# A change to a kernel

A Trainium2 kernel in raw Bass for eight cores. Each change is traced through the code before it is run; then its result is given, and at the end why.

## The inputs

From the reference program:

~~~python
D_MODEL = 1024
BATCH = 8
SEQ = 4096
DEPTH = 1
HEAD_DIM = 64
DIL_PAIRS = ((128, 1), (512, 4), (2048, 16))
DIL_HEADS_PER_GROUP = 4
DIL_HEADS = DIL_HEADS_PER_GROUP * len(DIL_PAIRS)
DIL_WIDTH = DIL_HEADS * HEAD_DIM
DIL_OUT = DIL_HEADS_PER_GROUP * HEAD_DIM
DIL_QBLOCK = 64
NA_HEADS = 8
NA_WIDTH = NA_HEADS * HEAD_DIM
GRID_W = 64
NA_KH_MAX = 8
NA_KW = 16
NA_QC = 16
NA_KC = NA_QC + NA_KW
N_EXPERTS = 16
EC_CAPACITY_FACTOR = 2
EXPERT_FF = 1024
ROPE_THETA = 10000.0
EPS = 1e-6
SPLIT_SIZES = (DIL_WIDTH, DIL_WIDTH, DIL_WIDTH, NA_WIDTH, NA_WIDTH, NA_WIDTH, D_MODEL, D_MODEL)
IN_COLS = sum(SPLIT_SIZES)
SPLIT_POINTS = tuple(sum(SPLIT_SIZES[:i + 1]) for i in range(len(SPLIT_SIZES) - 1))
def setup_inputs(seed: int = 0) -> dict:
    key = jax.random.key(seed)
    ks = jax.random.split(key, 16)
    f32 = jnp.float32
    def nrm(k, shape, scale):
        return jax.random.normal(k, shape, f32) * scale
    def gain(k, shape):
        return 1.0 + 0.05 * jax.random.normal(k, shape, f32)
    L = DEPTH
    return {
        'x': nrm(ks[0], (BATCH, SEQ, D_MODEL), 1.0),
        'norm1_g': gain(ks[1], (L, D_MODEL)),
        'w_in': nrm(ks[2], (L, D_MODEL, IN_COLS), D_MODEL ** -0.5),
        'dil_q_norm_g': gain(ks[3], (L, HEAD_DIM)),
        'dil_k_norm_g': gain(ks[4], (L, HEAD_DIM)),
        'na_q_norm_g': gain(ks[5], (L, HEAD_DIM)),
        'na_k_norm_g': gain(ks[6], (L, HEAD_DIM)),
        'na_rpb': nrm(ks[7], (L, NA_HEADS, 2 * NA_KH_MAX - 1, 2 * NA_KW - 1), 0.1),
        'w_dil_branch': nrm(ks[8], (L, DIL_OUT, D_MODEL), DIL_OUT ** -0.5),
        'w_na_branch': nrm(ks[9], (L, NA_WIDTH, D_MODEL), NA_WIDTH ** -0.5),
        'w_out': nrm(ks[10], (L, D_MODEL, D_MODEL), D_MODEL ** -0.5),
        'norm2_g': gain(ks[11], (L, D_MODEL)),
        'w_router': nrm(ks[12], (L, D_MODEL, N_EXPERTS), D_MODEL ** -0.5),
        'w_gate': nrm(ks[13], (L, N_EXPERTS, D_MODEL, EXPERT_FF), D_MODEL ** -0.5),
        'w_up': nrm(ks[14], (L, N_EXPERTS, D_MODEL, EXPERT_FF), D_MODEL ** -0.5),
        'w_down': nrm(ks[15], (L, N_EXPERTS, EXPERT_FF, D_MODEL), EXPERT_FF ** -0.5),
    }
~~~

## The kernel

This version passes the check below. Parts that the changes do not touch are left out, as marked.

~~~python
import itertools
import numpy as np
from contextlib import ExitStack
import concourse.bass as bass
import concourse.mybir as mybir
from concourse.bass_utils import run_bass_kernel_spmd
F32 = mybir.dt.float32
BF16 = mybir.dt.bfloat16
I32 = mybir.dt.int32
U32 = mybir.dt.uint32
AF = mybir.ActivationFunctionType
ALU = mybir.AluOpType
AX = mybir.AxisListType
S = 4096
D = 1024
NT = 32
EPS = 1e-6
NE = 16
CAP = 512
N_BISECT = 28
NA_ROW0 = [0] + [8 * i - 3 for i in range(1, 8)]
NA_NROW = [12] + [15] * 6 + [11]
NA_COL0 = [0, 9, 25, 41]
NA_NCOL = [24, 31, 31, 23]
NA_VAR = [0] + [1] * 6 + [2]
NA_VOFF = {}
# ... lines 27 to 31 left out
NA_ECOLS = _o
C_IDENT, C_BONES, C_RMAT, C_ONES, C_TRIU = 0, 128, 256, 384, 512
C_DMASK = 640
C_IOTA = C_DMASK + 512
C_RESET = C_IOTA + 512
C_TOK = C_RESET + 512
C_B8 = C_TOK + 64
C_SUM4 = C_B8 + 128
C_TOTAL = C_SUM4 + 16
def host_consts():
    c = np.zeros((128, C_TOTAL), np.float32)
    p = np.arange(128)
    c[:, C_IDENT:C_IDENT + 128] = np.eye(128)
    c[:, C_BONES:C_BONES + 128] = ((p[:, None] // 64) == (p[None, :] // 64)) / 64.0
    R = np.zeros((128, 128), np.float32)
    for i in range(128):
        if i % 64 < 32:
            R[i + 32, i] = -1.0
        else:
            R[i - 32, i] = 1.0
    c[:, C_RMAT:C_RMAT + 128] = R
    c[:, C_ONES:C_ONES + 128] = 1.0
    c[:, C_TRIU:C_TRIU + 128] = (p[:, None] < p[None, :])
    pk = p[:, None]
    q2 = np.arange(512)[None, :] % 256
    c[:, C_DMASK:C_DMASK + 512] = (((q2 >= pk) & (q2 - pk <= 128)) - 1.0) * 30000.0
    c[:, C_IOTA:C_IOTA + 512] = np.arange(512)[None, :]
    rs = np.ones(512, np.float32)
    rs[0::32] = 0.0
    c[:, C_RESET:C_RESET + 512] = rs[None, :]
    tok = np.arange(32)[None, :] * 128 + p[:, None]
    c[:, C_TOK:C_TOK + 32] = tok // 64
    c[:, C_TOK + 32:C_TOK + 64] = tok % 64
    c[:, C_B8:C_B8 + 128] = (p[:, None] // 8) == (p[None, :] // 8)
    c[:, C_SUM4:C_SUM4 + 16] = (p[:, None] % 32) == np.arange(16)[None, :]
    inv = (10000.0 ** (-np.arange(32, dtype=np.float32) / 32)).astype(np.float32)
    pos = np.arange(S, dtype=np.float32)
    ang = (pos[:, None] * inv[None, :]).astype(np.float32)
    cos = np.cos(ang).astype(np.float32).T
    sin = np.sin(ang).astype(np.float32).T
    cosT = np.tile(cos, (4, 1))
    sinT = np.tile(sin, (4, 1))
    negm = np.zeros((128, NA_ECOLS), np.float32)
    dri = np.zeros((128, NA_ECOLS), np.int64)
    dci = np.zeros((128, NA_ECOLS), np.int64)
    for m in range(4):
        for v, i in enumerate((0, 1, 7)):
            nr, ncol = NA_NROW[i], NA_NCOL[m]
            o = NA_VOFF[(v, m)]
            kr = (8 * i + p // 16)[:, None]
            kc = (16 * m + p % 16)[:, None]
            q = np.arange(nr * ncol)
            r = (NA_ROW0[i] + q // ncol)[None, :]
            qc = (NA_COL0[m] + q % ncol)[None, :]
            rs_ = np.clip(r - 4, 0, 56)
            ws = np.clip(qc - 8, 0, 48)
            valid = (kr >= rs_) & (kr < rs_ + 8) & (kc >= ws) & (kc < ws + 16)
            negm[:, o:o + nr * ncol] = (valid - 1.0) * 3750.0
            dri[:, o:o + nr * ncol] = np.clip(kr - r + 7, 0, 14)
            dci[:, o:o + nr * ncol] = np.clip(kc - qc + 15, 0, 30)
    return c, np.ascontiguousarray(cosT), np.ascontiguousarray(sinT), negm, dri, dci
W_SEGS = [('va', 1536, 768), ('qa', 0, 768), ('ka', 768, 768), ('qn', 2304, 512), ('kn', 2816, 512),
          ('vn', 3328, 512), ('ga', 3840, 1024), ('gn', 4864, 1024)]
QK_ROW = {'qa': 0, 'ka': 768, 'qn': 1536, 'kn': 2048}
V_COL = {'va': 0, 'vn': 768}
SG_ROW = {'ga': 0, 'gn': 1024}
GV_COL = {'qa': 0, 'ka': 1, 'qn': 2, 'kn': 3}
CW = 256
PRE = [1, 2, 3, 4, 6, 7, 9, 10, 12, 14]
def build_program():
    nc = bass.Bass("TRN2", target_bir_lowering=False)
    def din(name, shape, dt=F32):
        return nc.dram_tensor(name, list(shape), dt, kind="ExternalInput").ap()
    def dscr(name, shape, dt):
        return nc.dram_tensor(name, list(shape), dt, kind="Internal").ap()
# ... lines 107 to 123 left out
    out_d = nc.dram_tensor("out", [S, D], F32, kind="ExternalOutput").ap()
# ... lines 125 to 130 left out
    def sbuf(es, name, shape, dtype):
        uid[0] += 1
        return es.enter_context(nc.sbuf_tensor("sb%d_%s" % (uid[0], name), list(shape), dtype))
    def psum(es, name, shape, dtype):
        uid[0] += 1
        return es.enter_context(nc.psum_tensor("ps%d_%s" % (uid[0], name), list(shape), dtype))
    def sring(es, name, n, shape, dtype):
        return [sbuf(es, "%s%d" % (name, i), shape, dtype) for i in range(n)]
    def pring(es, name, n, shape, dtype):
        return [psum(es, "%s%d" % (name, i), shape, dtype) for i in range(n)]
    with ExitStack() as es:
        def sem(name):
            return es.enter_context(nc.semaphore(name))
        def sems(name, n):
            return [sem("%s%d" % (name, i)) for i in range(n)]
        cst = sbuf(es, "cst", [128, C_TOTAL], F32)
# ... lines 147 to 155 left out
        ident_f = cst[:, C_IDENT:C_IDENT + 128]
# ... lines 157 to 162 left out
        GD = [1, 4, 16]
        def expert_piece(x, j):
            src = (wg_d, wu_d, wg_d, wu_d, wd_d, wd_d)[j]
            hf = (0, 0, 1, 1, 0, 1)[j]
            return src[x].rearrange("(c p) f -> p c f", p=128)[:, 4 * hf:4 * hf + 4, :]
        def convert(e, k):
            n, m, c = k // 24, k % 24 // 8, k % 8
            e.dma_start(out=wcv_d[n, m, :, c, :], in_=(wg_d, wu_d, wd_d)[m][PRE[n], c * 128:(c + 1) * 128, :]).then_inc(cv_st, 16)
        N_CONV = 24 * len(PRE)
        conv_at = iter(range(N_CONV))
        def convert_next(e, n):
            for k in itertools.islice(conv_at, n):
                convert(e, k)
        NSTG, NVST = 8, 8
# ... lines 177 to 247 left out
        NB = len(itemsB)
# ... lines 249 to 278 left out
        def v_slot(n, j):
            return nvs[n] if j % 4 == 3 else nvs[n] + 1
        def v_stage(n, j):
            return vst[v_slot(n, j) % NVST][:, j % 4, :]
        def v_free(e, n, j):
            k = v_slot(n, j)
            if k > NVST:
                e.wait_ge(vst_st[k % NVST], 16 * ((k - 1) // NVST))
        def stage(n, tb):
            return stg[npair[n] % NSTG][:, (tb % 2) * 512:(tb % 2) * 512 + 512]
        def stg_free(e, n, tb):
            if tb % 2 == 0 and nst[n] > 1:
                e.wait_ge(stg_st[npair[n] % NSTG], 16 * (nst[n] - 1))
        def psA_free(e, n):
            _, ci, kd, a, b = itemsB[n]
            if kd == 'v' and a % 2 == 0:
                e.wait_ge(b_vact, nv_act[n])
            elif kd == 'v':
                e.wait_ge(b_vdve, nv_dve[n])
            elif kd == 'g':
                e.wait_ge(b_sig, ng[n])
            else:
                e.wait_ge(b_nrm, nq[n])
        def load_wchunk(e, ci):
            nm, col0, off = chunks[ci]
            if ci >= 4:
                e.wait_ge(b_mm, chunk_end[ci - 4])
            e.dma_start(out=wbf[ci % 4][:],
                        in_=win_d[:, col0:col0 + CW].rearrange("(c p) n -> p c n", p=128)).then_inc(w_ld[ci % 4], 16)
        def load_x(e, t):
            if t >= 6:
                e.wait_ge(a_xn, t - 5)
            e.dma_start(out=xt[t % 6][:], in_=x_d[t * 128:(t + 1) * 128, :]).then_inc(a_xld[t % 6], 16)
# ... lines 312 to 325 left out
        def B_v_act(e, n, j):
            e.wait_ge(b_mm, n + 1)
            if j % 4 == 0:
                v_free(e, n, j)
            e.copy(out=v_stage(n, j), in_=psA[n % 3][:, 0:CW]).then_inc(b_vact, 1)
        def B_v_dve(e, n, j):
            e.wait_ge(b_mm, n + 1)
            if j % 4 == 1:
                v_free(e, n, j)
            e.tensor_copy(out=v_stage(n, j), in_=psA[n % 3][:, 0:CW]).then_inc(b_vdve, 1)
        def B_v_sp(e, n, j):
            nm, col0, off = chunks[itemsB[n][1]]
            vc = V_COL[nm] + off
            e.wait_ge(b_vact, nv_act[n])
            e.wait_ge(b_vdve, nv_dve[n])
            e.dma_start(out=v_d[(j - 3) * 128:(j + 1) * 128, vc:vc + CW].rearrange("(a p) c -> p a c", p=128),
                        in_=vst[nvs[n] % NVST][:]).then_inc(vst_st[nvs[n] % NVST], 16)
# ... lines 343 to 359 left out
        def va_items(s):
            return range(3 * (s - 4), 3 * (s - 4) + 3) if s >= 4 else ()
# ... lines 362 to 378 left out
        def AB_act(e):
            for t in range(3):
                A_norm_act(e, t)
            for s in range(NT + 4):
                if s + 3 < NT:
                    A_norm_act(e, s + 3)
                for n in va_items(s):
                    j = itemsB[n][3]
                    if j % 2 == 0:
                        B_v_act(e, n, j)
# ... lines 389 to 402 left out
        def AB_pool(e):
            for ci in range(4):
                load_wchunk(e, ci)
            for t in range(NT):
                k = t % 3
                e.wait_ge(a_rr, t + 1)
                if t >= 3:
                    e.wait_ge(a_tr, t - 2)
                e.tensor_scalar(out=xn[k][:], in0=xt[t % 6][:], scalar1=rr[t % 6][:, 0:1], scalar2=1.0,
                                op0=ALU.mult, op1=ALU.mult).then_inc(a_xn, 1)
            load_wchunk(e, 4)
            load_wchunk(e, 5)
# ... lines 415 to 564 left out
        def B_store(e, n, dst, r0, tb):
            k = npair[n] % NSTG
            e.dma_start(out=dst[r0:r0 + 128, (tb - 1) * 512:(tb + 1) * 512], in_=stg[k][:]).then_inc(stg_st[k], 16)
        def B_done(e):
            for k in range(NSTG):
                e.wait_ge(stg_st[k], 16 * c_st[k])
            for k in range(NVST):
                e.wait_ge(vst_st[k], 16 * ((c_vs + NVST - 1 - (k - 1) % NVST) // NVST))
# ... lines 573 to 602 left out
        NC_ = len(itemsC)
        end_c = {pi: max(n for n in range(NC_) if itemsC[n][0] == pi) + 1 for pi in range(6)}
        NWIN = 8 * 6
        def c_cols(n):
            pi, r, jj = itemsC[n]
            L = S // GD[pairs[pi][0]]
            return (64 if jj == 0 else 0), (448 if jj == L // 256 - 1 else 512)
        def c_pieces(n):
            pi, r, jj = itemsC[n]
            L = S // GD[pairs[pi][0]]
# ... lines 613 to 628 left out
        def C_load_V(e, g):
            d = GD[g]
            nblk = S // d // 128
            for r in range(d):
                e.dma_start(out=Vg[g % 2][:, r * nblk:(r + 1) * nblk, :],
                            in_=v_d[:, g * 256:(g + 1) * 256].rearrange("(j p r) c -> r p j c", p=128, r=d)[r]).then_inc(vg_ld[g % 2], 16)
        def C_load_pair(e, pi):
            g, hp = pairs[pi]
            k_ = pi % 2
            row = (4 * g + 2 * hp) * 64
            if pi >= 2:
                e.wait_ge(c_s, end_c[pi - 2])
            e.dma_start(out=qD[k_][:], in_=qkT_d[row:row + 128, :]).then_inc(qd_ld[k_], 16)
            e.dma_start(out=kD[k_][:], in_=qkT_d[768 + row:768 + row + 128, :]).then_inc(qd_ld[k_], 16)
        def C_sp(e):
            B_done(e)
            C_load_pair(e, 0)
            C_load_V(e, 0)
            C_load_pair(e, 1)
            C_load_V(e, 1)
            C_load_pair(e, 2)
            C_load_pair(e, 3)
            e.wait_ge(c_win, 16)
            C_load_V(e, 2)
            C_load_pair(e, 4)
            C_load_pair(e, 5)
        def C_pe(e):
            B_done(e)
            e.wait_ge(cstb_rdy, 2)
            for i in range(NC_ + 1):
                if i < NC_:
# ... lines 660 to 663 left out
                    L = S // d
# ... lines 665 to 707 left out
        def c_tokens(buf, win):
            g, w = pairs[win // 8][0], win % 8
            d = GD[g]
            if g == 0:
                return buf[:, w * 512:(w + 1) * 512]
            if g == 1:
                return buf.rearrange("p (u r) -> p r u", r=d)[:, w // 2, (w % 2) * 512:(w % 2) * 512 + 512]
            return buf.rearrange("p (u r) -> p r u", r=d)[:, 2 * w:2 * w + 2, :]
        def c_like(ap, win):
            return ap.rearrange("p (r u) -> p r u", r=2) if pairs[win // 8][0] == 2 else ap
# ... lines 718 to 768 left out
        def C_pool(e):
            for w in range(40):
                e.wait_ge(c_win, w + 4)
                convert_next(e, 1)
        def C_done(e):
            e.wait_ge(c_yT, 16)
        esDE = ExitStack()
        attnT = sbuf(esDE, "attnT", [128, 4, S], BF16)
        PA = sbuf(esDE, "PA", [128, 2, D], BF16)
        PB = sbuf(esDE, "PB", [128, 4, D], BF16)
# ... lines 779 to 806 left out
        NGD = 4 * 32
        NBLK = 4 * 9
        def na_low(i):
            return (0, 4, 0) if i == 0 else (0, 7, 1)
        def na_high(i):
            return (4, 8, 0) if i == 0 else ((7, 8, 0) if i < 7 else (7, 4, 0))
        def D_load_pair(e, hp):
            k_ = hp % 2
            if hp >= 2:
                e.wait_ge(d_s, 32 * (hp - 1))
            e.dma_start(out=q2[k_][:], in_=qkT_d[1536 + hp * 128:1536 + hp * 128 + 128, :]).then_inc(q2_ld[k_], 16)
            e.dma_start(out=k2[k_][:], in_=qkT_d[2048 + hp * 128:2048 + hp * 128 + 128, :]).then_inc(q2_ld[k_], 16)
        def D_sp(e):
            C_done(e)
            for hp in range(4):
                D_load_pair(e, hp)
        def D_load_bias(e, h):
            if h >= 4:
                e.wait_ge(d_s, 32 * (h // 2 - 1))
            e.dma_start(out=Eh[h % 4][:], in_=nabias_d[h]).then_inc(nb_ld[h % 4], 16)
# ... lines 827 to 899 left out
        def D_act(e):
# ... lines 901 to 906 left out
            for G in range(NGD + 3):
# ... lines 908 to 913 left out
                if n >= 0 and n % 4 == 0 and (n % 32) // 4 >= 1:
                    B = (n // 32) * 9 + (n % 32) // 4
# ... lines 916 to 945 left out
        WO = sbuf(esE, "WO", [128, 8, D], BF16)
# ... lines 947 to 992 left out
        NU = 4 * NT + 32
        def tile_at(u, off):
            t = (u - off) // 4
            return t if (u - off) % 4 == 0 and 0 <= t < NT else None
        def half_at(u, off):
            q = u - off
            return q if 0 <= q < 128 else None
# ... lines 1000 to 1017 left out
        def E_pool(e):
# ... lines 1019 to 1021 left out
            for u in range(NU):
                q = half_at(u, 2)
                if q is not None:
# ... lines 1025 to 1029 left out
                    e.tensor_tensor(out=mT[tb % 2][:, ob, hf * 256:(hf + 1) * 256], in0=m1[q % 2][:], in1=m2[q % 2][:],
                                    op=ALU.add).then_inc(e_mT, 1)
        def E_dve(e):
            e.wait_ge(d_att, NBLK)
            e.wait_ge(wr_ld, 32)
            for u in range(NU):
                t = tile_at(u, 24)
                if t is not None:
# ... lines 1038 to 1044 left out
                    e.scalar_tensor_tensor(out=h2f[t % 2][:], in0=x1[t % 2][:], scalar=rr2[k_][:, 0:1], in1=g2r[:],
                                           op0=ALU.mult, op1=ALU.mult).then_inc(e_h2f, 1)
                t = tile_at(u, 21)
                if t is not None:
# ... lines 1049 to 1053 left out
                    for ch in range(2):
                        csl = slice(ch * 512, (ch + 1) * 512)
                        e.wait_ge(e_px, 2 * t + ch + 1)
                        e.tensor_tensor(out=x1[t % 2][:, csl], in0=psX[ch][:], in1=xt2[t % 2][:, csl], op=ALU.add).then_inc(e_x1, 1)
                q = half_at(u, 1)
                if q is not None:
# ... lines 1060 to 1064 left out
                    if q >= 2:
                        e.wait_ge(e_mT, q - 1)
                    e.tensor_tensor(out=m1[q % 2][:], in0=psE[q % 2][:, 0:256], in1=sg[tb % 2][:, ob, hsl], op=ALU.mult).then_inc(e_m, 1)
                    e.tensor_tensor(out=m2[q % 2][:], in0=psE[q % 2][:, 256:512], in1=sg[tb % 2][:, 8 + ob, hsl], op=ALU.mult).then_inc(e_m, 1)
            e.wait_ge(e_lg, NT)
            e.tensor_copy(out=lg_all[:].rearrange("p t e -> p (t e)"), in_=lgp[:]).then_inc(e_lgc, 1)
        def E_pe(e):
# ... lines 1072 to 1074 left out
            for u in range(NU):
                t = tile_at(u, 32)
                if t is not None:
                    e.wait_ge(e_lS, t + 1)
                    e.matmul(lgp[:, t * NE:(t + 1) * NE], lhsT=lS[t % 2][:], rhs=cst[:, C_SUM4:C_SUM4 + 16],
                             start=True, stop=True).then_inc(e_lg, 1)
                t = tile_at(u, 30)
                if t is not None:
# ... lines 1083 to 1101 left out
                if t is not None:
# ... lines 1103 to 1106 left out
                    for ch in range(2):
                        if t >= 1:
                            e.wait_ge(e_x1, 2 * t - 1 + ch)
                        for c in range(8):
                            ins = e.matmul(psX[ch][:], lhsT=mT[tb % 2][:, c, a * 128:(a + 1) * 128],
# ... lines 1112 to 1127 left out
        def E_act(e):
            e.wait_ge(d_att, NBLK)
            def load_gates(tb):
                if tb >= 2:
                    e.wait_ge(e_m, 32 * (tb - 1))
                e.dma_start(out=sg[tb % 2][:],
                            in_=sgT_d[:, tb * 512:(tb + 1) * 512].rearrange("(o p) t -> p o t", p=128)).then_inc(sg_ld[tb % 2], 16)
            load_gates(0)
            load_gates(1)
            for u in range(NU):
# ... lines 1138 to 1157 left out
                if t is not None:
                    k_ = t % 3
                    e.wait_ge(e_x1, 2 * t + 2)
                    if t >= 1:
                        e.wait_ge(e_rs, t)
                    e.activation(out=junk2[:], in_=x1[t % 2][:], func=AF.Square, accum_out=ss2[k_][:]).then_inc(e_ss, 1)
                    e.wait_ge(e_ss, t + 1)
                    if t >= 3:
                        e.wait_ge(e_rr, t - 2)
                    e.activation(out=rs2[k_][:], in_=ss2[k_][:], func=AF.Sqrt, scale=1.0 / D, bias=EPS).then_inc(e_rs, 1)
                if u % 16 == 2 and 2 <= (u - 2) // 16 + 1 < 8:
                    load_gates((u - 2) // 16 + 1)
        def E_done(e):
            e.wait_ge(e_lgc, 1)
            for k in range(2):
                e.wait_ge(out_st[k], 16 * 16)
                e.wait_ge(h2_st[k], 16 * 16)
# ... lines 1175 to 1186 left out
        esF = ExitStack()
        mx = sbuf(esF, "mx", [128, NT], F32)
        sh = sbuf(esF, "sh", [128, NT, NE], F32)
        sm = sbuf(esF, "sm", [128, NT], F32)
        affT = sbuf(esF, "affT", [128, NE, NT], F32)
        affS = sbuf(esF, "affS", [128, 512], F32)
        ge = sbuf(esF, "ge", [128, 512], BF16)
        lo = sbuf(esF, "lo", [128, 1], F32)
        mid = sbuf(esF, "mid", [128, 1], F32)
        got = sbuf(esF, "got", [128, 1], F32)
        cntp = sbuf(esF, "cntp", [128, 1], F32)
        sel = sbuf(esF, "sel", [128, 512], F32)
        csum = sbuf(esF, "csum", [128, 512], F32)
        slot = sbuf(esF, "slot", [128, 512], F32)
        ltb = sbuf(esF, "ltb", [128, 512], F32)
        slotm = sbuf(esF, "slotm", [128, 512], F32)
        r1 = sbuf(esF, "r1", [128, 512], F32)
# ... lines 1204 to 1213 left out
        cpsb = psum(esG, "cpsb", [128, 512], F32)
        esG.close()
        totp, ppp, ccp, tpa = psG[0], psG[1], psG[2], psG[3]
        f_v = sem("f_v")
        f_exp = sem("f_exp")
        f_cnt = sem("f_cnt")
        f_tot = sem("f_tot")
        f_sel = sem("f_sel")
        f_pp = sem("f_pp")
        f_aff = sem("f_aff")
        f_ts = sem("f_ts")
        f_lo = sem("f_lo")
        f_pool = sem("f_pool")
        def F_dve(e):
            nv = [0]
            def step(ins):
                nv[0] += 1
                ins.then_inc(f_v, 1)
                e.wait_ge(f_v, nv[0])
            E_done(e)
            step(e.tensor_reduce(out=mx[:], in_=lg_all[:], axis=AX.X, op=ALU.max))
            step(e.tensor_tensor(out=sh[:], in0=lg_all[:], in1=mx[:, :, None].to_broadcast([128, NT, NE]), op=ALU.subtract))
            e.wait_ge(f_exp, 1)
            step(e.tensor_reduce(out=sm[:], in_=sh[:], axis=AX.X, op=ALU.add))
            step(e.reciprocal(out=sm[:], in_=sm[:]))
            e.tensor_tensor(out=affT[:].rearrange("p e i -> p i e"), in0=sh[:],
                            in1=sm[:, :, None].to_broadcast([128, NT, NE]), op=ALU.mult).then_inc(f_aff, 1)
            step(e.memset(lo[:], 0.0))
            step(e.memset(mid[:], 0.5))
            e.wait_ge(f_ts, 1)
            step(e.tensor_copy(out=affS[:], in_=tpa[:]))
            for itb in range(N_BISECT):
                e.tensor_scalar(out=ge[:], in0=affS[:], scalar1=mid[:, 0:1], scalar2=0.0, op0=ALU.is_ge, op1=ALU.add,
                                accum_out=cntp[:]).then_inc(f_cnt, 1)
                e.wait_ge(f_tot, itb + 1)
                step(e.scalar_tensor_tensor(out=got[:], in0=totp[:, 0:1], scalar=float(CAP), in1=mid[:], op0=ALU.is_ge, op1=ALU.mult))
                step(e.tensor_scalar(out=mid[:], in0=got[:], scalar1=lo[:, 0:1], scalar2=0.5 ** (itb + 2), op0=ALU.max, op1=ALU.add))
                e.tensor_tensor(out=lo[:], in0=lo[:], in1=got[:], op=ALU.max).then_inc(f_lo, 1)
                e.wait_ge(f_lo, itb + 1)
            e.wait_ge(f_ts, 2)
            e.tensor_tensor(out=sel[:].rearrange("p (e i) -> p e i", i=NT), in0=affT[:],
                            in1=tpa[:, 0:128].rearrange("p (e s) -> p e s", s=8)[:, :, 0:1].to_broadcast([128, NE, NT]),
                            op=ALU.is_ge).then_inc(f_sel, 1)
            e.wait_ge(f_pp, 1)
            step(e.tensor_tensor_scan(out=csum[:], data0=cst[:, C_RESET:C_RESET + 512], data1=ccp[:],
                                      initial=0.0, op0=ALU.mult, op1=ALU.add))
            step(e.tensor_tensor(out=slot[:], in0=csum[:], in1=ccp[:], op=ALU.subtract))
            e.wait_ge(f_pp, 2)
            step(e.tensor_tensor(out=slot[:], in0=slot[:], in1=ppp[:], op=ALU.add))
            step(e.scalar_tensor_tensor(out=ltb[:], in0=slot[:], scalar=float(CAP), in1=sel[:], op0=ALU.is_lt, op1=ALU.mult))
            step(e.scalar_tensor_tensor(out=slotm[:], in0=slot[:], scalar=1.0, in1=ltb[:], op0=ALU.add, op1=ALU.mult))
            step(e.tensor_scalar(out=sli[:], in0=slotm[:], scalar1=-1.0, scalar2=None, op0=ALU.add))
            step(e.tensor_scalar(out=shi[:], in0=sli[:], scalar1=2, scalar2=None, op0=ALU.arith_shift_right))
            step(e.tensor_copy(out=shb[:], in_=shi[:]))
            step(e.tensor_scalar(out=shi[:], in0=sli[:], scalar1=3, scalar2=None, op0=ALU.bitwise_and))
            step(e.tensor_copy(out=slb[:], in_=shi[:]))
            e.wait_ge(f_pool, 8)
        def F_act(e):
            e.wait_ge(f_v, 2)
            e.activation(out=sh[:], in_=sh[:], func=AF.Exp).then_inc(f_exp, 1)
        def F_pool(e):
            e.tensor_copy(out=iob[:], in_=cst[:, C_IOTA:C_IOTA + 128]).then_inc(f_pool, 1)
            e.tensor_copy(out=vals[:, :, :, 0], in_=cst[:, C_TOK:C_TOK + 32][:, None, :].to_broadcast([128, NE, NT])).then_inc(f_pool, 1)
            e.tensor_copy(out=vals[:, :, :, 1], in_=cst[:, C_TOK + 32:C_TOK + 64][:, None, :].to_broadcast([128, NE, NT])).then_inc(f_pool, 1)
            r1v = r1[:].rearrange("p (e i) -> p e i", i=NT)
            e.wait_ge(f_aff, 1)
            e.tensor_copy(out=vals[:, :, :, 2], in_=affT[:]).then_inc(f_pool, 1)
            e.wait_ge(f_pool, 4)
            e.tensor_tensor(out=r1v, in0=affT[:], in1=vals[:, :, :, 2], op=ALU.subtract).then_inc(f_pool, 1)
            e.wait_ge(f_pool, 5)
            e.tensor_copy(out=vals[:, :, :, 3], in_=r1v).then_inc(f_pool, 1)
            e.wait_ge(f_pool, 6)
            e.tensor_tensor(out=r1v, in0=r1v, in1=vals[:, :, :, 3], op=ALU.subtract).then_inc(f_pool, 1)
            e.wait_ge(f_pool, 7)
            e.tensor_copy(out=vals[:, :, :, 4], in_=r1v).then_inc(f_pool, 1)
        def F_pe(e):
            E_done(e)
            e.wait_ge(f_aff, 1)
            for q in range(4):
                ins = e.transpose(tpa[:, q * 128:(q + 1) * 128], affT[:].rearrange("p e (s q) -> p q (e s)", q=4)[:, q], ident_f)
            ins.then_inc(f_ts, 1)
            for itb in range(N_BISECT):
                e.wait_ge(f_cnt, itb + 1)
                e.matmul(totp[:, 0:1], lhsT=cst[:, C_B8:C_B8 + 128], rhs=cntp[:], start=True, stop=True).then_inc(f_tot, 1)
            e.wait_ge(f_lo, N_BISECT)
            e.transpose(tpa[:, 0:128], lo[:, 0:1].to_broadcast([128, 128]), ident_f).then_inc(f_ts, 1)
            e.wait_ge(f_sel, 1)
            e.matmul(ccp[:], lhsT=ones_f, rhs=sel[:], start=True, stop=True).then_inc(f_pp, 1)
            e.matmul(ppp[:], lhsT=triu_f, rhs=sel[:], start=True, stop=True).then_inc(f_pp, 1)
        wg_ld = sems("wg_ld", 4)
        wc_ld = sems("wc_ld", 2)
        xg_ld = sems("xg_ld", 2)
# ... lines 1306 to 1320 left out
        g_dn = sem("g_dn")
        g_y = sem("g_y")
        def G_compact_dve(e, x):
            k_ = x % 2
            esl = slice(x * NT, (x + 1) * NT)
            if x >= 1:
                e.wait_ge(g_cp, x)
            e.tensor_tensor(out=He[:], in0=iob[:, None, :].to_broadcast([128, NT, 128]),
                            in1=shb[:, esl, None].to_broadcast([128, NT, 128]), op=ALU.is_equal)
            e.tensor_tensor(out=Le[:], in0=iob[:, None, 0:4].to_broadcast([128, NT, 4]),
                            in1=slb[:, esl, None].to_broadcast([128, NT, 4]), op=ALU.is_equal).then_inc(g_le, 1)
            e.wait_ge(g_le, x + 1)
            e.tensor_tensor(out=LVe[:], in0=Le[:, :, :, None].to_broadcast([128, NT, 4, 5]),
                            in1=vals[:, x, :, None, :].to_broadcast([128, NT, 4, 5]), op=ALU.mult).then_inc(g_he, 1)
        def G_index_dve(e, x):
            k_ = x % 2
            c3 = csb[k_][:].rearrange("p (a b) -> p a b", b=5)
            e.wait_ge(g_cs, x + 1)
            e.scalar_tensor_tensor(out=idf[k_][:], in0=c3[:, :, 0], scalar=64.0, in1=c3[:, :, 1],
                                   op0=ALU.mult, op1=ALU.add).then_inc(g_id, 1)
            e.wait_ge(g_id, 2 * x + 1)
            e.tensor_copy(out=idx_all[:, x, :], in_=idf[k_][:]).then_inc(g_idx, 1)
            e.wait_ge(g_idx, x + 1)
            e.tensor_tensor(out=idf[k_][:], in0=c3[:, :, 2], in1=c3[:, :, 3], op=ALU.add).then_inc(g_id, 1)
            e.wait_ge(g_id, 2 * x + 2)
            e.tensor_tensor(out=gate_all[:, x, :], in0=c3[:, :, 4], in1=idf[k_][:], op=ALU.add).then_inc(g_gt, 1)
        def G_compact_pe(e, x):
            e.wait_ge(g_he, x + 1)
            if x >= 1:
                e.wait_ge(g_cs, x)
            for i in range(NT):
                ins = e.matmul(cpsb[:, 0:20], lhsT=He[:, i, :], rhs=LVe[:, i].rearrange("p a b -> p (a b)"),
                               start=(i == 0), stop=(i == NT - 1))
            ins.then_inc(g_cp, 1)
        def G_compact_act(e, x):
            e.wait_ge(g_cp, x + 1)
            if x >= 2:
                e.wait_ge(g_gt, x - 1)
            e.copy(out=csb[x % 2][:], in_=cpsb[:, 0:20]).then_inc(g_cs, 1)
        def G_load(e, x, j):
            k_ = x % 2
            m, hf = (0, 1, 0, 1, 2, 2)[j], (0, 0, 1, 1, 0, 1)[j]
            if x >= 2:
                if j < 4:
                    e.wait_ge(g_pu, 8 * (x - 1))
                else:
                    e.wait_ge(g_dn, 8 * (x - 1))
            buf = wdn[k_] if j >= 4 else wgu[2 * k_ + j % 2]
            dst = buf[:, 4 * hf:4 * hf + 4, :]
            if x in PRE:
                e.dma_start(out=dst, in_=wcv_d[PRE.index(x), m, :, 4 * hf:4 * hf + 4, :]).then_inc(wg_ld[2 * k_ + j // 4], 16)
            else:
                e.dma_start(out=dst, in_=expert_piece(x, j)).then_inc(wc_ld[j // 4], 16)
        def G_loaded(e, x, dn):
            n_ = 32 if dn else 64
            if x in PRE:
                e.wait_ge(wg_ld[2 * (x % 2) + dn], n_ * len([y for y in PRE if y <= x and y % 2 == x % 2]))
            else:
                e.wait_ge(wc_ld[dn], n_ * len([y for y in range(x + 1) if y not in PRE]))
        def G_gather(e, x):
            e.wait_ge(g_idx, x + 1)
            for sc in range(4):
                s_ = (4 * x + sc) % 8
                if x >= 2:
                    e.wait_ge(g_tr, 4 * (x - 2) + sc + 1)
                e.indirect_dma_start(out=xg[s_][:], out_offset=None, in_=h2_d,
                                     in_offset=bass.IndirectOffsetOnAxis(ap=idx_all[:, x, sc:sc + 1], axis=0)).then_inc(xg_ld[x % 2], 16)
        def G_scatter(e, x):
            e.wait_ge(g_y, 8 * (x + 1))
            if x >= 1:
                for sc in range(4):
                    e.wait_ge(sc_st[sc], 16 * x)
            for sc in range(4):
                e.indirect_dma_start(out=out_d, out_offset=bass.IndirectOffsetOnAxis(ap=idx_all[:, x, sc:sc + 1], axis=0),
                                     in_=yst[sc][:], in_offset=None, compute_op=ALU.add).then_inc(sc_st[sc], 16)
        def G_pool(e):
            E_done(e)
            for x in range(2):
                for j in range(6):
                    if x not in PRE:
                        G_load(e, x, j)
            F_pool(e)
            G_gather(e, 0)
            G_gather(e, 1)
            for x in range(NE):
                if x + 2 < NE:
                    G_gather(e, x + 2)
                    for j in range(6):
                        if x + 2 not in PRE:
                            G_load(e, x + 2, j)
                G_scatter(e, x)
        def G_tr_pe(e, x):
            for sc in range(4):
                s_ = (4 * x + sc) % 8
                i = 4 * x + sc
                if sc == 0:
                    e.wait_ge(xg_ld[x % 2], 64 * (x // 2 + 1))
                if i >= 2:
                    if i % 2 == 0:
                        e.wait_ge(g_xa, i // 2)
                    else:
                        e.wait_ge(g_xd, i // 2)
                for c in range(8):
                    ins = e.transpose(tpG[sc % 2][:, c, :], xg[s_][:, c * 128:(c + 1) * 128], ident_b)
                ins.then_inc(g_tr, 1)
        def bank_free(e, i):
            x, j = i // 24, i % 24
            if j >= 16:
                e.wait_ge(g_y, 8 * x + j - 15)
            elif j % 2 == 0:
                e.wait_ge(g_sa, 8 * x + j // 2 + 1)
            else:
                e.wait_ge(g_at, 8 * x + j // 2 + 1)
        def G_pe(e):
            G_compact_pe(e, 0)
            G_tr_pe(e, 0)
            G_compact_pe(e, 1)
            for x in range(NE):
                xT = xinT[x % 2]
                aT = actT[x % 2]
                k_ = x % 2
                if x + 2 < NE:
                    G_compact_pe(e, x + 2)
                e.wait_ge(g_xa, 2 * (x + 1))
                e.wait_ge(g_xd, 2 * (x + 1))
                G_loaded(e, x, 0)
                for fh in range(2):
                    for fc in range(4):
                        i = 24 * x + 8 * fh + 2 * fc
                        fsl = slice((4 * fh + fc) * 128, (4 * fh + fc + 1) * 128)
                        pa, pu = psG[i % 5], psG[(i + 1) % 5]
                        if i >= 5:
                            bank_free(e, i - 5)
                        for c in range(8):
                            ins = e.matmul(pa[:], lhsT=wgu[2 * k_][:, c, fsl], rhs=xT[:, c, :],
                                           start=(c == 0), stop=(c == 7))
                        ins.then_inc(g_pa, 1)
                        if i + 1 >= 5:
                            bank_free(e, i - 4)
                        for c in range(8):
                            ins = e.matmul(pu[:], lhsT=wgu[2 * k_ + 1][:, c, fsl], rhs=xT[:, c, :],
                                           start=(c == 0), stop=(c == 7))
                        ins.then_inc(g_pu, 1)
                if x + 1 < NE:
                    G_tr_pe(e, x + 1)
                e.wait_ge(g_at, 8 * (x + 1))
                G_loaded(e, x, 1)
                for ch in range(2):
                    for sc in range(4):
                        i = 24 * x + 16 + 4 * ch + sc
                        bank_free(e, i - 5)
                        for fc in range(8):
                            ins = e.matmul(psG[i % 5][:], lhsT=aT[:, fc, sc * 128:(sc + 1) * 128], rhs=wdn[k_][:, fc, ch * 512:(ch + 1) * 512],
                                           start=(fc == 0), stop=(fc == 7))
                        ins.then_inc(g_dn, 1)
        def G_act(e):
            def tr_copies(x):
                if x >= 2:
                    e.wait_ge(g_pu, 8 * (x - 1))
                for sc in (0, 2):
                    e.wait_ge(g_tr, 4 * x + sc + 1)
                    e.copy(out=xinT[x % 2][:, :, sc * 128:(sc + 1) * 128], in_=tpG[0][:]).then_inc(g_xa, 1)
            G_compact_act(e, 0)
            tr_copies(0)
            G_compact_act(e, 1)
            for x in range(NE):
                if x + 2 < NE:
                    G_compact_act(e, x + 2)
                for fh in range(2):
                    for fc in range(4):
                        q = 8 * x + 4 * fh + fc
                        i = 24 * x + 8 * fh + 2 * fc
                        e.wait_ge(g_pa, q + 1)
                        if q >= 3:
                            e.wait_ge(g_at, q - 2)
                        e.activation(out=sa[q % 3][:], in_=psG[i % 5][:], func=AF.Silu).then_inc(g_sa, 1)
                if x + 1 < NE:
                    tr_copies(x + 1)
                for ch in range(2):
                    for sc in range(4):
                        i = 24 * x + 16 + 4 * ch + sc
                        e.wait_ge(g_dn, 8 * x + 4 * ch + sc + 1)
                        if ch == 0:
                            if sc == 0:
                                e.wait_ge(g_gt, x + 1)
                            if x >= 1:
                                e.wait_ge(sc_st[sc], 16 * x)
                        e.activation(out=yst[sc][:, ch * 512:(ch + 1) * 512], in_=psG[i % 5][:], func=AF.Copy,
                                     scale=gate_all[:, x, sc:sc + 1]).then_inc(g_y, 1)
        def G_dve(e):
            def tr_copies(x):
                if x >= 2:
                    e.wait_ge(g_pu, 8 * (x - 1))
                for sc in (1, 3):
                    e.wait_ge(g_tr, 4 * x + sc + 1)
                    e.tensor_copy(out=xinT[x % 2][:, :, sc * 128:(sc + 1) * 128], in_=tpG[1][:]).then_inc(g_xd, 1)
            G_compact_dve(e, 0)
            G_index_dve(e, 0)
            G_compact_dve(e, 1)
            tr_copies(0)
            G_index_dve(e, 1)
            for x in range(NE):
                if x + 2 < NE:
                    G_compact_dve(e, x + 2)
                    G_index_dve(e, x + 2)
                if x >= 2:
                    e.wait_ge(g_dn, 8 * (x - 1))
                for fh in range(2):
                    for fc in range(4):
                        q = 8 * x + 4 * fh + fc
                        i = 24 * x + 8 * fh + 2 * fc + 1
                        e.wait_ge(g_pu, q + 1)
                        e.wait_ge(g_sa, q + 1)
                        e.tensor_tensor(out=actT[x % 2][:, 4 * fh + fc, :], in0=sa[q % 3][:], in1=psG[i % 5][:],
                                        op=ALU.mult).then_inc(g_at, 1)
                if x + 1 < NE:
                    tr_copies(x + 1)
        def G_sp(e):
            E_done(e)
            e.wait_ge(cv_st, 16 * N_CONV)
            for x in PRE:
                for j in range(6):
                    G_load(e, x, j)
            for sc in range(4):
                e.wait_ge(sc_st[sc], 16 * NE)
        with nc.Block() as block:
            @block.tensor
            def _(e):
                AB_pe(e)
                B_pe(e)
                C_pe(e)
                D_pe(e)
                E_pe(e)
                F_pe(e)
                G_pe(e)
            @block.scalar
            def _(e):
                AB_act(e)
                B_act(e)
                C_act(e)
                D_act(e)
                E_act(e)
                F_act(e)
                G_act(e)
            @block.vector
            def _(e):
                AB_dve(e)
                B_dve(e)
                C_dve(e)
                D_dve(e)
                E_dve(e)
                F_dve(e)
                G_dve(e)
            @block.gpsimd
            def _(e):
                AB_pool(e)
                B_pool(e)
                C_pool(e)
                D_pool(e)
                E_pool(e)
                G_pool(e)
            @block.sync
            def _(e):
                AB_sp(e)
                B_sp(e)
                C_sp(e)
                D_sp(e)
                E_sp(e)
                G_sp(e)
    return nc
_CACHE = {}
def kernel(x, norm1_g, w_in, dil_q_norm_g, dil_k_norm_g, na_q_norm_g, na_k_norm_g, na_rpb,
# ... lines 1593 to 1597 left out
    gv = f(np.stack([np.tile(np.asarray(g)[0], 2) for g in (dil_q_norm_g, dil_k_norm_g, na_q_norm_g, na_k_norm_g)], axis=1))
# ... lines 1599 to 1615 left out
~~~

## The check

Each version is built for the chip and then run in the instruction-level simulator with its race detector on. The run must end, and the outputs must be finite and agree with the reference within bounds. A version can fail by a data race, a semaphore race, a deadlock, NaN or inf, wrong values, a read of memory that it has not written, or a refusal by the build. The simulator fills memory that was never written with NaN and refuses most reads of bytes that still belong to an earlier tile.

## Change 1, to the kernel above

~~~diff
--- before.py
+++ after.py
@@ -17,7 +17,7 @@
 EPS = 1e-6
 NE = 16
 CAP = 512
-N_BISECT = 28
+N_ROUND = 14
 NA_ROW0 = [0] + [8 * i - 3 for i in range(1, 8)]
 NA_NROW = [12] + [15] * 6 + [11]
 NA_COL0 = [0, 9, 25, 41]
@@ -37,7 +37,8 @@
 C_TOK = C_RESET + 512
 C_B8 = C_TOK + 64
 C_SUM4 = C_B8 + 128
-C_TOTAL = C_SUM4 + 16
+C_B8N = C_SUM4 + 16
+C_TOTAL = C_B8N + 128
 def host_consts():
     c = np.zeros((128, C_TOTAL), np.float32)
     p = np.arange(128)
@@ -63,6 +64,7 @@
     c[:, C_TOK:C_TOK + 32] = tok // 64
     c[:, C_TOK + 32:C_TOK + 64] = tok % 64
     c[:, C_B8:C_B8 + 128] = (p[:, None] // 8) == (p[None, :] // 8)
+    c[:, C_B8N:C_B8N + 128] = -0.5 * c[:, C_B8:C_B8 + 128]
     c[:, C_SUM4:C_SUM4 + 16] = (p[:, None] % 32) == np.arange(16)[None, :]
     inv = (10000.0 ** (-np.arange(32, dtype=np.float32) / 32)).astype(np.float32)
     pos = np.arange(S, dtype=np.float32)
@@ -1190,11 +1192,12 @@
         sm = sbuf(esF, "sm", [128, NT], F32)
         affT = sbuf(esF, "affT", [128, NE, NT], F32)
         affS = sbuf(esF, "affS", [128, 512], F32)
-        ge = sbuf(esF, "ge", [128, 512], BF16)
-        lo = sbuf(esF, "lo", [128, 1], F32)
-        mid = sbuf(esF, "mid", [128, 1], F32)
-        got = sbuf(esF, "got", [128, 1], F32)
-        cntp = sbuf(esF, "cntp", [128, 1], F32)
+        ge = sring(esF, "ge", 2, [128, 512], BF16)
+        gea = sbuf(esF, "gea", [128, 512], BF16)
+        mid = sbuf(esF, "mid", [128, 3], F32)
+        got = sring(esF, "got", 2, [128, 4], F32)
+        cntp = sbuf(esF, "cntp", [128, 2], F32)
+        cnta = sbuf(esF, "cnta", [128, 1], F32)
         sel = sbuf(esF, "sel", [128, 512], F32)
         csum = sbuf(esF, "csum", [128, 512], F32)
         slot = sbuf(esF, "slot", [128, 512], F32)
@@ -1217,11 +1220,14 @@
         f_v = sem("f_v")
         f_exp = sem("f_exp")
         f_cnt = sem("f_cnt")
+        f_cnta = sem("f_cnta")
+        f_mid = sem("f_mid")
         f_tot = sem("f_tot")
         f_sel = sem("f_sel")
         f_pp = sem("f_pp")
         f_aff = sem("f_aff")
         f_ts = sem("f_ts")
+        f_as = sem("f_as")
         f_lo = sem("f_lo")
         f_pool = sem("f_pool")
         def F_dve(e):
@@ -1238,18 +1244,26 @@
             step(e.reciprocal(out=sm[:], in_=sm[:]))
             e.tensor_tensor(out=affT[:].rearrange("p e i -> p i e"), in0=sh[:],
                             in1=sm[:, :, None].to_broadcast([128, NT, NE]), op=ALU.mult).then_inc(f_aff, 1)
-            step(e.memset(lo[:], 0.0))
-            step(e.memset(mid[:], 0.5))
+            base = cst[:, C_IOTA + 1:C_IOTA + 4]
+            step(e.memset(got[0][:], 0.0))
+            e.tensor_scalar(out=mid[:], in0=base, scalar1=0.25, scalar2=None, op0=ALU.mult).then_inc(f_mid, 1)
+            e.wait_ge(f_mid, 1)
             e.wait_ge(f_ts, 1)
-            step(e.tensor_copy(out=affS[:], in_=tpa[:]))
-            for itb in range(N_BISECT):
-                e.tensor_scalar(out=ge[:], in0=affS[:], scalar1=mid[:, 0:1], scalar2=0.0, op0=ALU.is_ge, op1=ALU.add,
-                                accum_out=cntp[:]).then_inc(f_cnt, 1)
-                e.wait_ge(f_tot, itb + 1)
-                step(e.scalar_tensor_tensor(out=got[:], in0=totp[:, 0:1], scalar=float(CAP), in1=mid[:], op0=ALU.is_ge, op1=ALU.mult))
-                step(e.tensor_scalar(out=mid[:], in0=got[:], scalar1=lo[:, 0:1], scalar2=0.5 ** (itb + 2), op0=ALU.max, op1=ALU.add))
-                e.tensor_tensor(out=lo[:], in0=lo[:], in1=got[:], op=ALU.max).then_inc(f_lo, 1)
-                e.wait_ge(f_lo, itb + 1)
+            e.tensor_copy(out=affS[:], in_=tpa[:]).then_inc(f_as, 1)
+            e.wait_ge(f_as, 1)
+            for r in range(N_ROUND):
+                g0, g1_ = got[r % 2], got[(r + 1) % 2]
+                for k in range(2):
+                    e.tensor_scalar(out=ge[k][:], in0=affS[:], scalar1=mid[:, k:k + 1], scalar2=0.0, op0=ALU.is_ge, op1=ALU.add,
+                                    accum_out=cntp[:, k:k + 1]).then_inc(f_cnt, 1)
+                e.wait_ge(f_tot, r + 1)
+                step(e.scalar_tensor_tensor(out=g0[:, 0:3], in0=totp[:, 0:3], scalar=float(CAP), in1=mid[:], op0=ALU.is_ge, op1=ALU.mult))
+                e.tensor_reduce(out=g1_[:, 3:4], in_=g0[:], axis=AX.X, op=ALU.max).then_inc(f_lo, 1)
+                e.wait_ge(f_lo, r + 1)
+                if r + 1 < N_ROUND:
+                    e.scalar_tensor_tensor(out=mid[:], in0=base, scalar=0.25 ** (r + 2), in1=g1_[:, 3:4].to_broadcast([128, 3]),
+                                           op0=ALU.mult, op1=ALU.add).then_inc(f_mid, 1)
+                    e.wait_ge(f_mid, r + 2)
             e.wait_ge(f_ts, 2)
             e.tensor_tensor(out=sel[:].rearrange("p (e i) -> p e i", i=NT), in0=affT[:],
                             in1=tpa[:, 0:128].rearrange("p (e s) -> p e s", s=8)[:, :, 0:1].to_broadcast([128, NE, NT]),
@@ -1271,6 +1285,12 @@
         def F_act(e):
             e.wait_ge(f_v, 2)
             e.activation(out=sh[:], in_=sh[:], func=AF.Exp).then_inc(f_exp, 1)
+            e.wait_ge(f_as, 1)
+            for r in range(N_ROUND):
+                e.wait_ge(f_mid, r + 1)
+                if r:
+                    e.wait_ge(f_tot, r)
+                e.activation(out=gea[:], in_=affS[:], func=AF.Sign, scale=-1.0, bias=mid[:, 2:3], accum_out=cnta[:]).then_inc(f_cnta, 1)
         def F_pool(e):
             e.tensor_copy(out=iob[:], in_=cst[:, C_IOTA:C_IOTA + 128]).then_inc(f_pool, 1)
             e.tensor_copy(out=vals[:, :, :, 0], in_=cst[:, C_TOK:C_TOK + 32][:, None, :].to_broadcast([128, NE, NT])).then_inc(f_pool, 1)
@@ -1292,11 +1312,16 @@
             for q in range(4):
                 ins = e.transpose(tpa[:, q * 128:(q + 1) * 128], affT[:].rearrange("p e (s q) -> p q (e s)", q=4)[:, q], ident_f)
             ins.then_inc(f_ts, 1)
-            for itb in range(N_BISECT):
-                e.wait_ge(f_cnt, itb + 1)
-                e.matmul(totp[:, 0:1], lhsT=cst[:, C_B8:C_B8 + 128], rhs=cntp[:], start=True, stop=True).then_inc(f_tot, 1)
-            e.wait_ge(f_lo, N_BISECT)
-            e.transpose(tpa[:, 0:128], lo[:, 0:1].to_broadcast([128, 128]), ident_f).then_inc(f_ts, 1)
+            for r in range(N_ROUND):
+                if r:
+                    e.wait_ge(f_lo, r)
+                e.matmul(totp[:, 2:3], lhsT=cst[:, C_B8:C_B8 + 128], rhs=cst[:, C_IOTA + 256:C_IOTA + 257], start=True, stop=False)
+                e.wait_ge(f_cnta, r + 1)
+                e.matmul(totp[:, 2:3], lhsT=cst[:, C_B8N:C_B8N + 128], rhs=cnta[:], start=False, stop=True)
+                e.wait_ge(f_cnt, 2 * (r + 1))
+                e.matmul(totp[:, 0:2], lhsT=cst[:, C_B8:C_B8 + 128], rhs=cntp[:], start=True, stop=True).then_inc(f_tot, 1)
+            e.wait_ge(f_lo, N_ROUND)
+            e.transpose(tpa[:, 0:128], got[N_ROUND % 2][:, 3:4].to_broadcast([128, 128]), ident_f).then_inc(f_ts, 1)
             e.wait_ge(f_sel, 1)
             e.matmul(ccp[:], lhsT=ones_f, rhs=sel[:], start=True, stop=True).then_inc(f_pp, 1)
             e.matmul(ppp[:], lhsT=triu_f, rhs=sel[:], start=True, stop=True).then_inc(f_pp, 1)
@@ -1386,11 +1411,11 @@
                 e.indirect_dma_start(out=xg[s_][:], out_offset=None, in_=h2_d,
                                      in_offset=bass.IndirectOffsetOnAxis(ap=idx_all[:, x, sc:sc + 1], axis=0)).then_inc(xg_ld[x % 2], 16)
         def G_scatter(e, x):
-            e.wait_ge(g_y, 8 * (x + 1))
             if x >= 1:
                 for sc in range(4):
                     e.wait_ge(sc_st[sc], 16 * x)
             for sc in range(4):
+                e.wait_ge(g_y, 8 * x + 2 * sc + 2)
                 e.indirect_dma_start(out=out_d, out_offset=bass.IndirectOffsetOnAxis(ap=idx_all[:, x, sc:sc + 1], axis=0),
                                      in_=yst[sc][:], in_offset=None, compute_op=ALU.add).then_inc(sc_st[sc], 16)
         def G_pool(e):
@@ -1405,10 +1430,13 @@
             for x in range(NE):
                 if x + 2 < NE:
                     G_gather(e, x + 2)
-                    for j in range(6):
+                    for j in range(4):
                         if x + 2 not in PRE:
                             G_load(e, x + 2, j)
                 G_scatter(e, x)
+                if x + 2 < NE and x + 2 not in PRE:
+                    for j in range(4, 6):
+                        G_load(e, x + 2, j)
         def G_tr_pe(e, x):
             for sc in range(4):
                 s_ = (4 * x + sc) % 8
@@ -1433,14 +1461,12 @@
                 e.wait_ge(g_at, 8 * x + j // 2 + 1)
         def G_pe(e):
             G_compact_pe(e, 0)
+            G_compact_pe(e, 1)
             G_tr_pe(e, 0)
-            G_compact_pe(e, 1)
             for x in range(NE):
                 xT = xinT[x % 2]
                 aT = actT[x % 2]
                 k_ = x % 2
-                if x + 2 < NE:
-                    G_compact_pe(e, x + 2)
                 e.wait_ge(g_xa, 2 * (x + 1))
                 e.wait_ge(g_xd, 2 * (x + 1))
                 G_loaded(e, x, 0)
@@ -1461,13 +1487,15 @@
                             ins = e.matmul(pu[:], lhsT=wgu[2 * k_ + 1][:, c, fsl], rhs=xT[:, c, :],
                                            start=(c == 0), stop=(c == 7))
                         ins.then_inc(g_pu, 1)
+                    if fh == 0 and x + 2 < NE:
+                        G_compact_pe(e, x + 2)
                 if x + 1 < NE:
                     G_tr_pe(e, x + 1)
                 e.wait_ge(g_at, 8 * (x + 1))
                 G_loaded(e, x, 1)
-                for ch in range(2):
-                    for sc in range(4):
-                        i = 24 * x + 16 + 4 * ch + sc
+                for sc in range(4):
+                    for ch in range(2):
+                        i = 24 * x + 16 + 2 * sc + ch
                         bank_free(e, i - 5)
                         for fc in range(8):
                             ins = e.matmul(psG[i % 5][:], lhsT=aT[:, fc, sc * 128:(sc + 1) * 128], rhs=wdn[k_][:, fc, ch * 512:(ch + 1) * 512],
@@ -1481,12 +1509,12 @@
                     e.wait_ge(g_tr, 4 * x + sc + 1)
                     e.copy(out=xinT[x % 2][:, :, sc * 128:(sc + 1) * 128], in_=tpG[0][:]).then_inc(g_xa, 1)
             G_compact_act(e, 0)
+            G_compact_act(e, 1)
             tr_copies(0)
-            G_compact_act(e, 1)
             for x in range(NE):
-                if x + 2 < NE:
-                    G_compact_act(e, x + 2)
                 for fh in range(2):
+                    if fh == 1 and x + 2 < NE:
+                        G_compact_act(e, x + 2)
                     for fc in range(4):
                         q = 8 * x + 4 * fh + fc
                         i = 24 * x + 8 * fh + 2 * fc
@@ -1496,10 +1524,10 @@
                         e.activation(out=sa[q % 3][:], in_=psG[i % 5][:], func=AF.Silu).then_inc(g_sa, 1)
                 if x + 1 < NE:
                     tr_copies(x + 1)
-                for ch in range(2):
-                    for sc in range(4):
-                        i = 24 * x + 16 + 4 * ch + sc
-                        e.wait_ge(g_dn, 8 * x + 4 * ch + sc + 1)
+                for sc in range(4):
+                    for ch in range(2):
+                        i = 24 * x + 16 + 2 * sc + ch
+                        e.wait_ge(g_dn, 8 * x + 2 * sc + ch + 1)
                         if ch == 0:
                             if sc == 0:
                                 e.wait_ge(g_gt, x + 1)
@@ -1517,15 +1545,17 @@
             G_compact_dve(e, 0)
             G_index_dve(e, 0)
             G_compact_dve(e, 1)
+            G_index_dve(e, 1)
+            G_compact_dve(e, 2)
             tr_copies(0)
-            G_index_dve(e, 1)
             for x in range(NE):
-                if x + 2 < NE:
+                if x >= 1 and x + 2 < NE:
                     G_compact_dve(e, x + 2)
-                    G_index_dve(e, x + 2)
                 if x >= 2:
                     e.wait_ge(g_dn, 8 * (x - 1))
                 for fh in range(2):
+                    if fh == 1 and x + 2 < NE:
+                        G_index_dve(e, x + 2)
                     for fc in range(4):
                         q = 8 * x + 4 * fh + fc
                         i = 24 * x + 8 * fh + 2 * fc + 1
~~~

### Trace

1. The diff, in order.
- Constants: `N_BISECT = 28` becomes `N_ROUND = 14`; `C_B8N` adds 128 columns to `cst` holding -0.5 times the block-of-8 matrix.
- Buffers: `ge` and `got` become rings of 2; `gea` and `cnta` are new; `mid` is [128,3], `cntp` [128,2]; `lo` goes.
- Semaphores: `f_cnta`, `f_mid`, `f_as` are new.
- F_dve: a four-way search with three thresholds per round; F_act counts the third; F_pe sums into `totp[:, 0:3]` (psG[0]) and transposes `got[N_ROUND % 2][:, 3:4]`.
- G_scatter: one `g_y` wait per `sc`. G_pool: loads 4 and 5 of expert x+2 follow scatter x.
- G_pe, G_act: compaction of x+2 moves between the `fh` halves; G_dve: the index of x+2 moves there; the down phase iterates `sc` outside `ch`.

2. Constants. Is `C_B8N` written under that name and inside `cst`? host_consts fills it right after C_B8, and C_TOTAL covers it. The DMA of `cst` is in lines left out, but `cst` has C_TOTAL columns. `C_IOTA + 1..3` holds 1, 2, 3 and `C_IOTA + 256` holds 256.

3. Third count. Is it the same number? affS holds 8 partitions of 512 per expert, 4096 values. Sign(mid - a) sums to L - G, with L below and G above. The matrix products give 8 * 256 - 0.5 * (L - G) = 2048 - 0.5 * (L - G) = G when nothing ties, because L + G = 4096. A tie counts a half, which shifts only a comparison at an exact equality. All sums are small multiples of 0.5 and exact in fp32.

4. The search by hand. Round 0: mid = .25, .5, .75; got[0] is memset to 0. `g0[:, 0:3]` takes the thresholds whose count reaches 512; the reduction of four columns writes got[1][:,3]. `mid = base * 0.25**2 + lo`: sixteenths above lo. Round 1: got[1][:,0:3] is written and column 3 was written in round 0, so no unwritten column is read; the result goes to got[0][:,3]. Round 13: g0 = got[1], result in got[0][:,3]. PE reads `got[14 % 2]` = got[0]. Resolution is 4^-14 = 2^-28, as 28 halvings gave. Counts are monotone, so the maximum is right.

5. DVE hazards in F. Can `mid` be rewritten while ACT reads it? The rewrite follows `f_tot` r+1; PE issues that matmul after `f_cnta` r+1, which ACT raises on completing its read. `cntp` in round r+1 is written after the same f_tot, hence after PE's read. The two `ge[k]` writes of successive rounds are separated by PE's wait `f_cnt, 2 * (r + 1)`. got: the product is a `step`, the reduction waits f_lo, the mid update waits f_mid. All same-engine read-after-writes therefore have a semaphore; the Trainium skill's Vector page says that DRAIN alone does not make them safe.

6. ACT in F. `affS` is read after `f_as` 1. In round r >= 1 it waits `f_tot` r before rewriting `cnta` and `gea`; f_tot r follows PE's read of cnta. The bias is a [128,1] SBUF pointer, and Sign is among the functions in the skill's precision table. The accumulator overwrites per instruction, the form `ss2` already relies on without a clear.

7. PSUM accumulation. Does `start=True` on `totp[:, 0:2]` spoil column 2? Column 2's group is start/stop=False, then start=False/stop=True, with only a wait between and no other matmul to psG[0]. The next start=True clears bits over the bank, not data, per the Trainium skill's PSUM page, and no later matmul of that round accumulates onto column 2. DVE then reads three columns after f_tot, raised by the last matmul; matmuls complete in program order. The next round's start on column 2 sets a fresh value.

8. Early PE write. The column-2 matmul of round r >= 1 waits `f_lo` r, which follows DVE's `step` reading totp, so the bank is quiet. In round 0 it runs after `E_done` and `f_aff`; f_aff follows f_exp, so DVE and ACT are beyond phase E and any earlier tile in that bank. DVE may be copying tpa (psG[3]) then, another bank.

9. Operands. The product has one PSUM input, totp; mid is SBUF at partition 0. base and the broadcast got column both start at partition 0. Growth is about 2.6 KiB; the total cannot be formed from the printed lines.

10. Prologue order. DVE: compact 0, index 0, compact 1, index 1, compact 2, copies 0. PE: compact 0, compact 1, transposes 0. ACT: compact 0, compact 1, copies 0. PE compact 1 needs g_he 2 and g_cs 1; DVE compact 1 needs g_cp 1; index 1 needs g_cs 2, from ACT compact 1 after g_cp 2; DVE compact 2 needs g_cp 2. PE transposes 0 need gather 0, which needs g_idx 1. No cycle.

11. Steady state, could gather x+2 before scatter x block? Take x = 1. Pool waits g_idx 4: DVE index 3 at fh 1, needing g_cs 4 from ACT at fh 1, needing g_cp 4 from PE after fh 0, needing g_he 4 from DVE compact 3 at the start of x = 1, needing g_cp 3 (PE during x = 0). PE's fh 0 bank waits need ACT's sa and DVE's products of fh 0, issued before ACT's compaction wait and DVE's index wait at fh 1, and g_y of expert 0. Those do not need Pool's gather 3. ACT's yst writes of x = 1 need scatter 0, earlier on Pool. The chain ends. At x = 14, 15 the guards skip.

12. Reuse in compaction. `He`, `Le`, `LVe` are rewritten after `g_cp, x`. `cpsb` is rewritten after `g_cs, x`. ACT's csb write for x+2 waits g_gt x+1, so index x has finished with csb and idf[x%2].

13. Down phase. i = 24x+16+2sc+ch gives ordinals 0..7 in PE and in ACT alike; `g_dn` 8x+2sc+ch+1 matches, and bank_free's `8 * x + j - 15` counts that same ordinal. Scatter sc waits 8x+2sc+2, both halves of yst[sc]: 2, 4, 6, 8 for x = 0. Both yst halves of the next expert follow `sc_st[sc]` 16x at ch = 0. Scatter x still waits for all four of x-1, which the accumulating-DMA rule demands.

14. Moved loads. Expert 5's pieces 4, 5 are issued after scatter 3 and wait g_dn 32, so wdn[1] is free. PE needs them only in expert 5. Could `wc_ld` be met by another expert? 13 and 15: pieces 0..3 of 15 wait g_pu 112, after 13's G_loaded; pieces 4, 5 wait g_dn 112, likewise. Scatter 13 needs nothing of expert 15.

15. Weighing. No fault was found. The riskiest new access is DVE's read of totp column 2 after a later start=True in its bank; it closes because only bits are cleared and f_tot sits on the last matmul. The remaining risk is the unseen space total and the builder's handling of Sign. The forecast is a pass.

Verdict before the run: it passes the check (chance of passing: 88 in 100).

### Result

The version passed the check. It also gave the right result on a Trainium2 chip.

## Why change 1 passed

A near version failed with a data race:

~~~text
RaceCondition: Single-core race (core 0)
WRITE(sb201_ge) without proper synchronization with prior op WRITE(sb201_ge) which is DVE instruction #1141, but this WRITE is only synchronized with DVE instructions through #1140.
Prior Instruction I-24942 : DVE TensorScalarPtr out=[dt.bfloat16@sb201_ge_set:[[512, 128], [1, 512]], dt.float32@sb206_cntp_set:[[2, 128], [1, 1]]] in=[dt.float32@sb200_affS_set:[[512, 128], [1, 512]], dt.float32@sb203_mid_set:[[3, 128], [1, 1]], 0] op0=AluOpType.is_ge reverse0=False op1=AluOpType.add reverse1=False apply_transpose=False is_tensor_scalar_addr=False is_scalar_tensor_tensor=False is_tensor_tensor_scan=False negate_second_output=False 
[cut]
~~~

From that version to this one:

~~~diff
--- before.py
+++ after.py
@@ -1193,5 +1193,5 @@
         affT = sbuf(esF, "affT", [128, NE, NT], F32)
         affS = sbuf(esF, "affS", [128, 512], F32)
-        ge = sbuf(esF, "ge", [128, 512], BF16)
+        ge = sring(esF, "ge", 2, [128, 512], BF16)
         gea = sbuf(esF, "gea", [128, 512], BF16)
         mid = sbuf(esF, "mid", [128, 3], F32)
@@ -1255,7 +1255,6 @@
                 g0, g1_ = got[r % 2], got[(r + 1) % 2]
                 for k in range(2):
-                    ins = e.tensor_scalar(out=ge[:], in0=affS[:], scalar1=mid[:, k:k + 1], scalar2=0.0, op0=ALU.is_ge, op1=ALU.add,
-                                          accum_out=cntp[:, k:k + 1])
-                ins.then_inc(f_cnt, 1)
+                    e.tensor_scalar(out=ge[k][:], in0=affS[:], scalar1=mid[:, k:k + 1], scalar2=0.0, op0=ALU.is_ge, op1=ALU.add,
+                                    accum_out=cntp[:, k:k + 1]).then_inc(f_cnt, 1)
                 e.wait_ge(f_tot, r + 1)
                 step(e.scalar_tensor_tensor(out=g0[:, 0:3], in0=totp[:, 0:3], scalar=float(CAP), in1=mid[:], op0=ALU.is_ge, op1=ALU.mult))
@@ -1320,5 +1319,5 @@
                 e.wait_ge(f_cnta, r + 1)
                 e.matmul(totp[:, 2:3], lhsT=cst[:, C_B8N:C_B8N + 128], rhs=cnta[:], start=False, stop=True)
-                e.wait_ge(f_cnt, r + 1)
+                e.wait_ge(f_cnt, 2 * (r + 1))
                 e.matmul(totp[:, 0:2], lhsT=cst[:, C_B8:C_B8 + 128], rhs=cntp[:], start=True, stop=True).then_inc(f_tot, 1)
             e.wait_ge(f_lo, N_ROUND)
~~~

The easiest break is the pair of counting instructions in one round. Nothing waits between `k = 0` and `k = 1`, so two writes of one buffer there would be unordered. This version gives each its own target, `out=ge[k][:]`, and its own column, `cntp[:, k:k + 1]`.

Across rounds the same `ge[k]` is rewritten only after a chain: each instruction carries `.then_inc(f_cnt, 1)`, PE waits `f_cnt, 2 * (r + 1)` before the matmul that raises `f_tot`, and DVE waits `f_tot, r + 1`. Round 0 needs 2, round 13 needs 28, both reached exactly.

The near version wrote `ge[:]` twice and incremented only after the second. Its message reports a WRITE of `sb201_ge` against prior WRITE #1141, ordered only through #1140. The later instruction is cut off; likely it is `k = 1` of the same round. The deciding rule comes from the message: two DVE writes of the same bytes need synchronization, and queue order did not count.

The printed code never reads `ge`, so wrong values from that overlap on a chip look unlikely (not run).

The trace in hindsight. The forecast was right. Step 5 decided it, with the `f_cnt` and `f_tot` chain that orders `ge[k]` across rounds. It did not take up the two writes inside one round, which is where the near version failed; the separate `ge[0]` and `ge[1]` close that pair. Step 15 ranked the column 2 read of `totp` as riskiest instead, a real question but not the one the near run exposes. The result settles the open doubts about space and about Sign with a bias pointer. Step 2 rested on the left-out load of `cst`, and step 9 could not form the space total.

To carry over. When a loop adds back-to-back instructions on DVE, check that each writes its own bytes, scratch outputs included, or that a semaphore wait or an explicit drain orders the writes, and recount the waiter's total when each instruction increments.
